# A change to a kernel

A Trainium2 kernel in raw Bass. Each change is traced through the code before it is run; then its result is given, and at the end why.

## The inputs

From the reference program:

~~~python
D_MODEL = 2048
BATCH = 1
SEQ = 256
DEPTH = 1
DEC_BATCH = 8
DEC_SEQ = 4
PAST_LEN = 2048
PAGE_SIZE = 128
GDN_HEADS = 8
GDN_DK = 128
GDN_DV = 128
GDN_CONV = 4
MLSTM_HEADS = 8
MLSTM_DK = 128
MLSTM_DV = 128
D_FF = 5632
FFN_CONV = 3
CHUNK = 64
EPS = 1e-6
GDN_QK = GDN_HEADS * GDN_DK
GDN_V = GDN_HEADS * GDN_DV
GDN_QKV = 2 * GDN_QK + GDN_V
ML_QK = MLSTM_HEADS * MLSTM_DK
ML_V = MLSTM_HEADS * MLSTM_DV
ML_QKV = 2 * ML_QK + ML_V
IN_SIZES = (GDN_QKV, GDN_V, GDN_HEADS, GDN_HEADS, ML_QKV, MLSTM_HEADS, MLSTM_HEADS, ML_V, D_MODEL, D_MODEL)
IN_COLS = sum(IN_SIZES)
kernel_name = 'hybrid_gdn_mlstm_convffn_step'
~~~

The reference program's inputs, by name, type and shape:

~~~text
x_prompt: float32 [1, 256, 2048]
x_sample: float32 [8, 4, 2048]
state_gdn_conv: float32 [1, 8, 3, 3072]
state_gdn_S: float32 [1, 8, 8, 128, 128]
state_ml_C: float32 [1, 8, 8, 128, 128]
state_ml_n: float32 [1, 8, 8, 128]
state_ml_m: float32 [1, 8, 8]
state_ffn_conv: float32 [1, 8, 2, 11264]
norm_mix_w: float32 [1, 2048]
w_in: float32 [1, 2048, 12320]
gdn_conv_w: float32 [1, 4, 3072]
gdn_A_log: float32 [1, 8]
gdn_dt_bias: float32 [1, 8]
gdn_norm_w: float32 [1, 128]
w_branch_a: float32 [1, 1024, 2048]
ml_b_i: float32 [1, 8]
ml_b_f: float32 [1, 8]
w_branch_b: float32 [1, 1024, 2048]
w_out: float32 [1, 2048, 2048]
norm_ffn_w: float32 [1, 2048]
w_up: float32 [1, 2048, 11264]
ffn_conv_w: float32 [1, 3, 11264]
w_down: float32 [1, 5632, 2048]
norm_final_w: float32 [2048]
~~~

## The kernel

This version passes the check below. Parts that the changes do not touch are left out, as marked.

~~~python
import concourse.bass as bass
from concourse import mybir
from concourse.alu_op_type import AluOpType as ALU
from contextlib import ExitStack
P = 128
F32 = mybir.dt.float32
F32R = mybir.dt.float32r
ACT = mybir.ActivationFunctionType
EPS = 1e-6
NEG = -1e30
SIG_MIN = -40.0
EXP_LN = "natural_log_exp_and_others"
# ... lines 13 to 19 left out
class Steps:
    def __init__(self, sem, names):
        self.sem, self.names, self.at = sem, names.split(), 0
        assert len(set(self.names)) == len(self.names)
    def done(self, name):
        assert self.names[self.at % len(self.names)] == name, (name, self.names[self.at % len(self.names)])
        self.at += 1
        return self.sem, 1
    def after(self, name, r=0):
        return self.sem, r * len(self.names) + self.names.index(name) + 1
    def before(self, r):
        return self.sem, r * len(self.names)
# ... lines 32 to 41 left out
def build(nc, a, o):
    D = a["w_in"].shape[1]
    KT = D // P
    TP = a["x_prompt"].shape[1]
    NB, L = a["x_sample"].shape[0], a["x_sample"].shape[1]
    TS = NB * L
    T = TP + TS
    CH = 128
    NCH = TP // CH
    H = a["state_gdn_S"].shape[2]
# ... lines 52 to 56 left out
    GW, FW = GPAD + TP + NB * GS, FPAD + TP + NB * FS
    GV, FV = GW - GPAD, FW - FPAD
# ... lines 59 to 67 left out
    QSCALE = float(P) ** -0.5
    PARTS = [(P, 0, 0), (P, P, 1), (TS, TP, 2)]
# ... lines 70 to 74 left out
    MR = 2 * T + TS + NB
# ... lines 76 to 83 left out
    m_scr = nc.dram_tensor("mlstm_rows", [H, MR], F32, kind="Internal").ap()
    q_gate, q_branch, q_out, q_ffn = 16, 24, 28, 32
# ... lines 86 to 92 stand in the diff
        end = nc.sbuf_usable_end
        top = (nc.sbuf_base + 31) // 32 * 32
        def size_of(shape):
# ... lines 96 to 99 left out
        class Region:
            def __init__(self, at, nbytes):
                self.at, self.end = at, at + nbytes
                assert self.end <= end, (self.end, end)
            def put(self, name, shape, dt=F32):
                n = size_of(shape)
                assert self.at + n <= self.end, (name, self.at + n - self.end)
                t = nc.alloc_sbuf_tensor_at(name, shape, dt, offset=self.at)
                self.at += n
                return t
# ... lines 110 to 112 left out
        b_gq = b_lo + 4 * 4 * P * 4
        n_gq = 37152
# ... lines 115 to 123 left out
        def tiles(name, at, n, dt=F32):
            return nc.alloc_sbuf_tensor_at(name, [P, n, T], dt, offset=at)
        zm = tiles("mqkvo", b_zm, 4 * H)
# ... lines 127 to 143 left out
        mx = Region(b_mx, end - b_mx)
        ident = mx.put("ident", [P, P])
        ones = mx.put("ones", [P, P])
        incl = mx.put("mask_chunk", [P, P])
# ... lines 148 to 153 stand in the diff
        wn = mx.put("norm_w", [P, 3, KT])
        wgn = mx.put("gdn_norm_w_t", [P, 1])
        eps = mx.put("eps_col", [P, 1])
# ... lines 157 to 165 left out
        s1 = Region(b_e, 2 * H * TB)
        g_row, m_row = s1.put("gdn_rows_sb", [H, 3, T]), s1.put("mlstm_rows_sb", [H, MR])
# ... lines 168 to 177 stand in the diff
        gq = [sx.put(f"gdn_qkv{i}", [P, 3, GW]) for i in range(2)]
        sg_at = sx.at
        sg = sx.put("sig", [P, 3 * GV + T])
        s6 = Region(sg_at, size_of([P, 3 * GV + T]))
        rn = s6.put("rn", [P, 2, T])
        sq = s6.put("sq", [P, 2, T])
        qkv = sx.put("qkv", [P, 3, T])
        grow = sx.put("gdn_rows_b", [P, 3, T])
        s2 = Region(sx.at, 4 * TB)
        dec, bd, nt0, psb = (sx.put(n, [P, T]) for n in ("decay", "beta_decay", "nt0", "p_sb"))
        cv = s2.put("conv_out", [P, 3 * GV])
# ... lines 189 to 204 stand in the diff
        ss = sy.put("S_sample", [P, NB, P])
        oldr = sy.put("gdn_old", [P, 3 * H, OLD])
        g_lrow = sy.put("gdn_last_rows", [NR, 3, P])
        s8 = Region(b_scr, n_scr)
        kw, vt = s8.put("kw", [P, 3, P]), s8.put("vt", [P, 3, P + 1])
# ... lines 210 to 215 stand in the diff
        ctn = s8.put("ct_n", [P, P + 1])
        cout = s8.put("C_prompt", [P, P])
# ... lines 218 to 224 stand in the diff
        u_out = s10.put("ffn_last_sel", [P, 8, FPAD * (1 + NB)])
        u_lrow = s10.put("ffn_last_rows", [FPAD * (1 + NB), 2, NG])
# ... lines 227 to 235 left out
        ps = ctx.enter_context(nc.psum_tensor("products", [P, 4, NG], F32))
        pm = ctx.enter_context(nc.psum_tensor("mixer", [P, 4, NG], F32))
        bo, bw, bu = pm[:, 3], ps[:, 2], ps[:, 3]
        def sem(name):
            return ctx.enter_context(nc.semaphore(name))
# ... lines 241 to 248 left out
        stored, ss_out, cs_out = sem("outputs_stored"), sem("S_stored"), sem("C_stored")
        lrow_out, y_out = sem("last_rows_stored"), sem("y_stored")
        st_a = Steps(sem("start_act"), "sq0 sq1 sq2 lnp lns expp exps " + " ".join(f"hi{f}" for f in range(KT)) + " smhi")
        st_d = Steps(sem("start_dve"), "xs0 xs1 xs2 cw nw ns old0 old1 old2 " + " ".join(f"lo{f}" for f in range(KT)) + " smlo")
# ... lines 253 to 280 stand in the diff
        vt_ones, uu_zero = sem("vt_ones_set"), sem("u_pads_zero")
        br_d = Steps(sem("branch_dve"), "s0 s1 lo0 lo1 s2 s3 lo2 lo3")
        ot_t = Steps(sem("out_pe"), "x0 x1 x2 x3")
# ... lines 284 to 304 left out
        def spaced(ap, step):
            return bass.AP(tensor=ap.tensor, offset=ap.offset, ap=list(ap.ap)[:-1] + [[step, NB], [1, L]])
        def one(t, i):
# ... lines 308 to 313 stand in the diff
            eng.nop(nofuse=True)
        def freed(g, m):
            return bank_free, 4 * g + (m + 5)
        def in_place(kind, i, m=3):
            return freed(QUAD_OF[kind, i], m)
# ... lines 319 to 331 left out
        def _(sp):
# ... lines 333 to 434 left out
        def _(pool):
            made = [0]
            def done(instruction):
                made[0] += 1
                instruction.then_inc(consts, 1)
                pool.wait_ge(consts, made[0])
            def keep(t, pattern, base, channel, fill=0.0, op=ALU.is_ge):
                done(pool.affine_select(out=t, in_=t, compare_op=op, fill=fill, base=base,
                                        pattern=pattern, channel_multiplier=channel))
# ... lines 444 to 459 left out
            for k in range(NLEV):
# ... lines 461 to 464 left out
                keep(half, [[-2 * s, P // (2 * s)], [0, s]], 0, 1)
                keep(half, [[2 * s, P // (2 * s)], [0, s]], s - 1, -1)
# ... lines 467 to 472 stand in the diff
                    pool.wait_ge(*prep_d.after("cv23", h - 2))
                    pool.wait_ge(*prep_a.after("c2", h - 2))
                    pool.wait_ge(*prep_p.after("lb", h - 2))
                old = oldr[:].rearrange("p (t h) n -> p h t n", h=H)[:, h]
# ... lines 477 to 483 stand in the diff
                    pool.wait_ge(*prep_t.after("last", h - 1))
                pool.tensor_copy(g_last[:, :, 0:GPAD], g[:, :, TP:TP + GPAD]).then_inc(*prep_p.done("la"))
# ... lines 486 to 492 left out
                pool.tensor_scalar(sg[:, 0:3 * GV], cv[:], SIG_MIN, None, ALU.max).then_inc(*prep_p.done("clamp"))
# ... lines 494 to 496 left out
                pool.tensor_tensor(z[:], z[:], sg[:, 3 * GV:], ALU.mult).then_inc(*prep_p.done("zz"))
# ... lines 498 to 500 left out
                pool.tensor_tensor(sq[:], qkv[:, 0:2], qkv[:, 0:2], ALU.mult).then_inc(*prep_p.done("sq"))
                pool.wait_ge(grow_in, 16 * (h + 1))
                if h >= 2:
                    pool.wait_ge(*scan_d.before(h - 1))
                    pool.wait_ge(*scan_p.before(h - 1))
# ... lines 506 to 513 stand in the diff
                pool.wait_ge(*scan_a.after("vn_s", h))
                if h:
                    pool.wait_ge(*scan_t.before(h))
                else:
# ... lines 518 to 525 stand in the diff
                pool.tensor_tensor(ss[:], ss[:], ec[:, NCH:].unsqueeze(2).to_broadcast([P, NB, P]), ALU.mult)\
                    .then_inc(*scan_p.done("sse"))
                yield 17
                pool.wait_ge(*scan_d.after("go", h))
# ... lines 530 to 540 stand in the diff
                                   ALU.mult).then_inc(*mp.done("cs"))
# ... lines 542 to 592 left out
        def _(act):
# ... lines 594 to 627 left out
            def gates_rows():
# ... lines 629 to 642 left out
                nc.scalar.activation(g_row[:, 2], sp_out[:, 1], ACT.Exp, scale=-1.0).then_inc(*gate_a.done("beta"))
                yield 12
# ... lines 645 to 650 stand in the diff
                yield 15
# ... lines 652 to 667 left out
            def evacuate(t):
                (kind, i), m = ORDER[t // 4], t % 4
                act.wait_ge(blocks, 4 * (t + 1))
                src = ps[:, t % 2, 0:T]
# ... lines 672 to 694 left out
                else:
# ... lines 696 to 698 left out
                    if m == 0 and i == 5:
                        for steps in (scan_d, scan_a, scan_p, scan_t):
                            act.wait_ge(*steps.before(H))
# ... lines 702 to 708 stand in the diff
                act.wait_ge(*old_p.before(h + 1))
                for steps in (prep_d, prep_p, prep_t):
                    act.wait_ge(*steps.before(h))
                for t in range(3):
                    nc.scalar.activation(cv[:, t * GV:(t + 1) * GV], g[:, t, 0:GV], ACT.Copy,
                                         scale=gcw[:, 0, t * H + h:t * H + h + 1]).then_inc(*prep_a.done(f"c{t}"))
# ... lines 715 to 739 left out
                act.wait_ge(*prep_a.after("rn1", h))
                nc.scalar.activation(rn[:], rn[:], ACT.Exp, scale=-0.5).then_inc(*prep_a.done("rn2"))
                yield 10
# ... lines 743 to 759 stand in the diff
                    if l == 1:
                        nc.scalar.activation(psb[0:TS, TP:T], pm[0:TS, 2, TP:T], ACT.Copy).then_inc(*prep_a.done("psb1s"))
                    nc.scalar.activation(psb[:, 0:TP], pm[:, 2, 0:TP], ACT.Copy).then_inc(*prep_a.done(f"psb{l}"))
# ... lines 763 to 765 left out
            def scan(h):
# ... lines 767 to 772 left out
                act.wait_ge(*scan_t.after("T1", h))
# ... lines 774 to 783 stand in the diff
                nc.scalar.activation(sqo[:], bo[:, 0:T], ACT.Square).then_inc(*scan_a.done("sqo"))
# ... lines 785 to 815 left out
            def mlstm(i):
                yield 0
                act.wait_ge(*md_.after("Ds", i))
                nc.scalar.activation(md[:, 0:TP + P], md[:, 0:TP + P], ACT.Exp).then_inc(*ma.done("d1"))
                nc.scalar.activation(md[0:TS, TP + P:], md[0:TS, TP + P:], ACT.Exp).then_inc(*ma.done("d2"))
# ... lines 821 to 832 stand in the diff
                    nc.scalar.activation(cts[:, 4 * half:4 * half + 4].rearrange("p b k -> p (b k)"), bank,
                                         ACT.Copy).then_inc(*ma.done(f"ct{half}"))
# ... lines 835 to 856 left out
                act.wait_ge(*md_.after("ho", i))
                nc.scalar.activation(one(mh_hi, i), mh[:], ACT.Copy).then_inc(*ma.done("hi"))
# ... lines 859 to 865 stand in the diff
                if slot and slot % 4 == 0:
# ... lines 867 to 896 left out
            with act.Fori(0, 4) as i:
# ... lines 898 to 901 left out
                def evacuate(m, done):
                    act.wait_ge(*freed(i + g_out, m))
                    nc.scalar.activation(one(f_hi, 4 * i + m), one(x2, 4 * i + m), ACT.Copy,
                                         scale=wn[:, 1, bass.ds(4 * i + m, 1)]).then_inc(*ot_a.done(f"hi{m}"))
# ... lines 906 to 913 left out
            for c, n in enumerate(CHUNKS):
                def up(i, tail_next):
                    r = i + g0
                    def tap(dst, m, name, offset):
                        act.wait_ge(*freed(2 * i + (g + (offset > 0)), m))
                        nc.scalar.activation(dst[:, m], uu[:, m, 0:FV], ACT.Copy,
                                             scale=fcw[:, 0, bass.ds(4 * r + (m + offset), 1)]).then_inc(*up_a.done(f"{name}{m}"))
# ... lines 921 to 970 left out
        def _(dve):
            tt, tc, ts, stt = nc.vector.tensor_tensor, nc.vector.tensor_copy, nc.vector.tensor_scalar, nc.vector.scalar_tensor_tensor
# ... lines 973 to 985 left out
            nc.vector.tensor_copy(n_s[:].rearrange("p b h -> p (b h)"), pm[:, 0, 256:256 + NB * H]).then_inc(*st_d.done("ns"))
# ... lines 987 to 998 left out
            def g(name, instruction):
                instruction.then_inc(*gate_d.done(name))
                step(gate_d, name)
# ... lines 1002 to 1009 left out
            def gates_rows():
# ... lines 1011 to 1043 left out
                g("gl2", tt(seqd(e_row[:]), seqd(G)[..., L - 1:].to_broadcast([H, NB, L]), seqd(G), ALU.subtract))
                yield 15
# ... lines 1046 to 1052 stand in the diff
                g("b1", tc(b_row[:, 0:CH], cum[1][:, 1, 0:CH]))
                g("b2", ts(b_row[:, CH:TP], cum[1][:, 1, CH:TP], cum[1][:, 1, CH - 1:CH], None, ALU.add))
# ... lines 1055 to 1061 left out
                cm_p, cm_s = cmx[0][:], cmx[1][:]
# ... lines 1063 to 1078 left out
                yield 26
                g("sw1", ts(cm_p[:, 0:TP], c_row[:, 0:TP], mxl[:, 0:1], None, ALU.subtract))
# ... lines 1081 to 1094 stand in the diff
                    if then:
                        step(prep_d, name, h)
# ... lines 1097 to 1113 left out
                cv3, sg3 = cv[:].rearrange("p (t g) -> p t g", t=3), sg[:, 0:3 * GV].rearrange("p (t g) -> p t g", t=3)
# ... lines 1115 to 1141 left out
                def part(t, n, cc):
# ... lines 1143 to 1172 left out
                yield 24
                dve.wait_ge(*prep_t.after("xx6", h))
# ... lines 1175 to 1181 stand in the diff
                dve.wait_ge(*scan_t.after("u0", h))
                dve.wait_ge(ss_out, 32 * h)
# ... lines 1184 to 1192 left out
                d("rs", stt(r_s[:], bw[0:TS, 3 * P:], nbeta[0:TS, 2, h:h + 1], bv[0:TS, 2], ALU.mult, ALU.add))
                yield 16
# ... lines 1195 to 1204 stand in the diff
                yield 19
                dve.wait_ge(*scan_a.after("hi", h))
# ... lines 1207 to 1214 left out
            def mlstm(i):
                def d(name, instruction):
                    instruction.then_inc(*md_.done(name))
# ... lines 1218 to 1256 left out
                dve.wait_ge(*ma.after("so3", i))
                d("ho", tt(mh[:], mh[:], so[:], ALU.mult))
# ... lines 1259 to 1267 stand in the diff
            front(dve, lambda slot: split_lo(0, slot + 3, 4),
                  [Lane(0, gates_rows())] + [Lane(PREP_AT[h], prepare(h)) for h in range(H)]
# ... lines 1270 to 1316 left out
            for c, n in enumerate(CHUNKS):
# ... lines 1318 to 1378 left out
                else:
                    for i in range(4):
                        at = 4 * n * i
# ... lines 1382 to 1389 left out
        def _(pe):
            mm = nc.tensor.matmul
            def turn(out, in_, n):
                return nc.tensor.transpose(out, in_, ident[0:n, 0:n])
# ... lines 1394 to 1414 left out
            def gates_rows():
                yield 2
                pe.wait_ge(*st_d.after("smlo"))
                for k in range(KT):
                    last = product(pm[:, 3, 0:T], sm_hi[:, k], sm_lo[:, k], h_hi[:, k], h_lo[:, k], k == 0, k == KT - 1)
# ... lines 1420 to 1439 stand in the diff
                pe.wait_ge(*prep_d.before(h))
                for t in range(3):
# ... lines 1442 to 1446 left out
                for t in range(2):
                    last = mm(pm[:, t, 0:T], ones[:], sq[:, t], start=True, stop=True)
                last.then_inc(*prep_t.done("norm"))
# ... lines 1450 to 1456 stand in the diff
                    pe.wait_ge(*gate_d.after("nbB"))
                for n, t0, c in PARTS:
                    cc = slice(t0, t0 + n)
# ... lines 1460 to 1466 stand in the diff
                last.then_inc(*prep_t.done("kq"))
                yield 12
                pe.wait_ge(*prep_d.after("xt2", h))
                for n, t0, c in PARTS:
# ... lines 1471 to 1483 stand in the diff
                        cc = slice(t0, t0 + n)
                        last = mm(pm[0:n, 2, cc], nt[0:n, cc], xx[0:n, 0, cc], start=True, stop=True)
# ... lines 1486 to 1488 left out
                    for n, t0, c in parts:
                        cc = slice(t0, t0 + n)
# ... lines 1491 to 1501 left out
                for c in range(NCH):
                    last = mm(pm[0:64, 1, 64 * c:64 * c + 64], psb[64:P, 64 * c:64 * c + 64], xx[64:P, 1, P * c + 64:P * c + P],
# ... lines 1504 to 1510 stand in the diff
                pe.wait_ge(*scan_d.before(h))
                pe.wait_ge(*scan_a.before(h))
# ... lines 1513 to 1524 left out
                mm(bw[:, 2 * P:3 * P], xx[:, 1, c1], rr[:], start=True, stop=True).then_inc(*scan_t.done("T1"))
                yield 6
# ... lines 1527 to 1533 stand in the diff
                mm(bo[:, c1], S[:], qe[:, c1], start=True, stop=False)
# ... lines 1535 to 1563 stand in the diff
                if i == 0:
# ... lines 1565 to 1575 stand in the diff
                mm(pm[0:TS, 2, TP + P:MS], k_t[:, TP:T], q_t[:, TP:T], start=True, stop=True).then_inc(*mt.done("kq"))
                yield 1
                pe.wait_ge(cs_in, 16 * (i + 1))
                for half, bank in enumerate((pm[:, 3], bw)):
                    for b in range(4):
                        last = turn(bank[:, b * P:(b + 1) * P], cs[i % 2][:, 4 * half + b], P)
# ... lines 1582 to 1588 stand in the diff
                    last = mm(pm[:, bank, P:TP], lhs[1], mpt[:, TP:TP + P], start=False, stop=True)
                last.then_inc(*mt.done("num"))
# ... lines 1591 to 1597 left out
                for b in range(NB):
                    cc = slice(b * L, b * L + L)
# ... lines 1600 to 1603 left out
                pe.wait_ge(*md_.after("ns2", i))
# ... lines 1605 to 1613 stand in the diff
                if j == 0:
                    pe.wait_ge(bank_free, t + 3)
                pe.wait_ge(lo_ready, slot + 1)
                for k in range(4):
                    kk = 4 * j + k
# ... lines 1619 to 1623 left out
            def column_tile(q, b0, n, bank, free, x_hi, x_lo, ring, mixer=None, stages=0, b_all=0, n_all=16, x_last=None):
                pe.wait_ge(bank_free, free)
                for j in range(n):
# ... lines 1627 to 1629 left out
                    hi, lo = ring_slot(whi, whi2, b0 + j, ring), ring_slot(wlo, wlo2, b0 + j, ring)
                    for k in range(4):
                        kk = 4 * j + k
# ... lines 1633 to 1648 left out
            with pe.Fori(0, 4) as i:
                for u in range(4):
                    x_hi, x_lo = ((go_hi, go_lo), (mh_hi, mh_lo))[u % 2]
                    pe.wait_ge(bank_free, 8 * i + (4 * g_branch + 2 * u + 2))
                    for j in range(4):
                        pe.wait_ge(lo_ready, 16 * (i + q_branch) + (4 * u + j + 1))
                        for k in range(4):
                            kk = 2 * j + k // 2
# ... lines 1657 to 1737 left out
    one = lambda n: (1, x[0]) + arrays[n].shape[2:]
# ... lines 1739 to 1744 left out
~~~

## The check

Each version is built for the chip and then run in the instruction-level simulator with its race detector on. The run must end, and the outputs must be finite and agree with the reference within bounds. A version can fail by a data race, a semaphore race, a deadlock, NaN or inf, wrong values, a read of memory that it has not written, or a refusal by the build. The simulator fills memory that was never written with NaN and refuses most reads of bytes that still belong to an earlier tile.

## Change 1, to the kernel above

~~~diff
--- before.py
+++ after.py
@@ -86,7 +86,7 @@
     g_gate, g_branch, g_out, g_ffn = 16, 24, 32, 36
     assert len(ORDER) == q_branch
     CHUNKS = [4, 4, 3]
-    N_CONST = 5 + 4 * 2 - 1 + 4 * 6 + 3 + 1
+    N_CONST = 5 + 4 * 2 - 1 + 4 * 6 + 3 + 1 + 9
     N_STORED, N_GROW, N_LROW = 4, 2 * H, 2 * H + 4 * sum(CHUNKS)
     ctx = ExitStack()
     with ctx:
@@ -148,6 +148,7 @@
         incl_s = mx.put("mask_seq", [TS, TS])
         lev = mx.put("mask_level", [P, NLEV, P])
         seq = mx.put("seq_of", [TS, NB])
+        seq2 = mx.put("seq_of_pair", [P, 2])
         gcw = mx.put("gdn_conv_w_t", [P, GC, 3 * H])
         cols = mx.put("token_cols", [P, 5, 3, H])
         nbeta = mx.put("minus_beta", [P, 3, H])
@@ -168,10 +169,11 @@
         sp_in, sp_out = s1.put("sp_in", [H, 3, T]), s1.put("sp_out", [H, 3, T])
         c_row, e_row = s1.put("c_row", [H, T]), s1.put("e_row", [H, T])
         b_row, mmx = s1.put("b_row", [H, T]), s1.put("m_max", [H, T])
-        s1b = Region(b_gq + n_gq - 4224, 4224)
+        s1b = Region(b_gq + n_gq - 1376, 1376)
         mxl, m_new, f_row = s1b.put("m_last", [H, 1 + NB]), s1b.put("m_new", [H, 1 + NB]), s1b.put("b_last", [H, 1 + NB])
         ig = s1b.put("ig", [H, T])
         s1c = Region(b_zm + 24 * TB, 8 * TB)
+        e4, sw4 = s1c.put("e_sample_4", [H, P]), s1c.put("sw_sample_4", [H, P])
         cum = [s1c.put(f"cum{i}", [H, 2, T]) for i in range(2)]
         cmx = [s1c.put(f"cum_max{i}", [H, T]) for i in range(2)]
         sx, sy = Region(b_gq, n_gq), Region(b_scr, n_scr)
@@ -189,16 +191,19 @@
         at_, nt1 = bd, dec
         handed = []
         for par, reg in enumerate((sx, sy)):
-            qe, ke, pt = (reg.put(f"{n}_{par}", [P, T]) for n in ("qe", "ke", "pt"))
+            kq = reg.put(f"ke_qe_{par}", [P, 2, T])
+            ke, qe, pt = kq[:, 0], kq[:, 1], reg.put(f"pt_{par}", [P, T])
             kg, bv = (reg.put(f"{n}_{par}", [P, 3, P]) for n in ("kg", "bv"))
             xx = reg.put(f"x_xt_{par}", [P, 2, T])
             ec = reg.put(f"eg_last_{par}", [P, NCH + NB])
-            handed.append((qe, ke, pt, kg, bv, xx, ec))
-        vnm = sx.put("v_new_by_seq", [TS, NB, P])
+            x4 = reg.put(f"xt_sample_{par}", [TS, P])
+            handed.append((x4, kq, qe, ke, pt, kg, bv, xx, ec))
+        vnm = sx.put("v_new_by_seq", [P, 2, P])
+        k4 = sx.put("k_sample_4", [P, P])
         zt = [sy.put(f"z{i}", [P, T]) for i in range(3)]
         S, rr = sy.put("S", [P, P]), sy.put("resid", [P, P])
         vn = [sy.put(f"v_new{i}", [P, P]) for i in range(2)]
-        ks_s, r_s, vn_s = sy.put("ks_sample", [P, TS]), sy.put("resid_s", [TS, P]), sy.put("v_new_s", [TS, P])
+        ks_s, r_s, vn_s = sy.put("ks_sample", [P, 2, TS]), sy.put("resid_s", [TS, P]), sy.put("v_new_s", [P, P])
         gout, rso = sy.put("gdn_out", [P, T]), sy.put("rs_o", [P, T])
         sqo = rso
         g_last = sy.put("gdn_last_cols", [P, 3, NR])
@@ -210,6 +215,7 @@
         md = s8.put("m_decay", [P, MS])
         mpt = md
         mrow = s8.put("mlstm_rows_b", [P, MR])
+        kv4 = s8.put("kv_sample_4", [P, 2, P])
         qw, prd = s8.put("qw", [P, TS]), s8.put("qw_n", [P, TS])
         so = s8.put("sig_o", [P, T])
         dn, mh = s8.put("den", [P, T]), s8.put("mh", [P, T])
@@ -218,7 +224,7 @@
         cs = [s8.put(f"C_sample{i}", [P, NB, P]) for i in range(2)]
         cts_at = s8.at
         cts = s8.put("Ct_sample", [P, NB, P])
-        km = nc.alloc_sbuf_tensor_at("kw_by_seq", [TS, NB, P], F32, offset=cts_at)
+        km = nc.alloc_sbuf_tensor_at("kw_by_seq", [P, 2, P], F32, offset=cts_at)
         s10 = Region(b_scr, n_scr)
         xg = s10.put("x_group", [P, 3, NG])
         st_rows = s10.put("ffn_old_rows", [NB * FPAD, 2, NG])
@@ -253,28 +259,28 @@
         st_t = Steps(sem("start_pe"), "consts old " + " ".join(f"x{f}" for f in range(KT)) + " small")
         LEVELS = range(1, NLEV)
         old_p = Steps(sem("gdn_old_pool"), "put")
-        prep_a = Steps(sem("prep_act"), "c0 c1 c2 lr sg1 sg2 sg3 d1 d2 rn1 rn2 kg0 kg1 kg2 x0a x0b psb1s "
+        prep_a = Steps(sem("prep_act"), "c0 c1 c2 lr sg1 sg2 sg3 d1 d2 rn1 rn2 kg0 kg1 x0a x0b kg2 psb1s "
                        + " ".join(f"psb{l}" for l in LEVELS) + " psb6")
         prep_d = Steps(sem("prep_dve"), " ".join(f"cv{t}{j}" for j in range(1, GC) for t in range(3))
                        + " clampz qkv1 qkv2 d0 d1 d2 bd1 bd2 k q ke qe bv0 bv1 bv2 at1 at2 n0a n0b xt1 xt2 pt1 pt2 n1a n1b xx1s "
                        + " ".join(f"xx{l} n{l + 1}" for l in LEVELS[:-1]) + " xx5 xx6")
-        prep_p = Steps(sem("prep_pool"), "la lb clamp zz sq ec1 ec2")
-        prep_t = Steps(sem("prep_pe"), "last norm tr kk kq x0 " + " ".join(f"p{l} xx{l}" for l in LEVELS) + " p6 xx6")
+        prep_p = Steps(sem("prep_pool"), "la lb clamp zz sq ec1 ec2 k4 x4")
+        prep_t = Steps(sem("prep_pe"), "last norm tr kk kq x0 trs " + " ".join(f"p{l} xx{l}" for l in LEVELS) + " p6 xx6")
         scan_a = Steps(sem("scan_act"), "vn0 vn1 ks_s vn_s sqo rs1 rs2 hi")
         scan_d = Steps(sem("scan_dve"), "S0 R1 S1 rs go ss1 ss2 lo")
         scan_p = Steps(sem("scan_pool"), "vnm sse goz")
         scan_t = Steps(sem("scan_pe"), "T0 u0 k1 T1 ksS u1 trS TS oS nrm Ss1 Ss2")
-        ma = Steps(sem("mlstm_act"), "d1 d2 kw0 kw1 kw2 v0 v1 ct0 ct1 so1 so2 so3 abs cp hi")
-        md_ = Steps(sem("mlstm_dve"), "so D0 D0b D1 Ds pt1 pt2 qw prs C0 np ns ns2 mx rc h ho cs1 cs2 lo")
-        mp = Steps(sem("mlstm_pool"), "km cs")
+        ma = Steps(sem("mlstm_act"), "d1 d2 kw0 kw1 kw2 v0 ct0 ct1 so1 so2 so3 abs cp hi")
+        md_ = Steps(sem("mlstm_dve"), "so D0 D0b D1 Ds pt1 pt2 qw prs C0 np ns ns2 mx rc h ho cs1 cs2 cs3 cs4 lo")
+        mp = Steps(sem("mlstm_pool"), "kv4 km cs")
         mt = Steps(sem("mlstm_pe"), "ktr vtr kq ct0 ct1 num ns so cp C")
-        gate_a = Steps(sem("gates_act"), "expA abs exp ln beta eG er wi emt fw sw")
+        gate_a = Steps(sem("gates_act"), "expA abs exp ln beta eG er4 er wi emt fw sw")
         DOUBLE = range(7)
         gate_d = Steps(sem("gates_dve"), "ga gb mf mi sp g lf "
                        + " ".join(f"s{k}a s{k}b" + (f" s{k}c s{k}d" if k < 2 else "") for k in DOUBLE)
-                       + " G1 G2 gl1 gl2 colsA colsB nbA nbB b1 b2 b3 c "
+                       + " G1 G2 gl1 gl2 colsA colsB colsE nbA nbB b1 b2 b3 c "
                        + " ".join(f"x{k}a x{k}b" + (f" x{k}c x{k}d" if k < 2 else "") for k in DOUBLE)
-                       + " cm2 z0 mm1 mm2 bl1 bl2 ml1 ml2 mnew negmx wi1 emt fw sw1 sw2 ksc colsC colsD")
+                       + " cm2 z0 mm1 mm2 bl1 bl2 ml1 ml2 mnew negmx wi1 emt fw sw1 sw2 ksc4 ksc colsC colsD colsF")
         gate_t = Steps(sem("gates_pe"), "cols cols2")
         no_t, no_a = Steps(sem("n_pe"), "tr"), Steps(sem("n_act"), "s p")
         br_a = Steps(sem("branch_act"), "sa0 sa1 sb0 sb1 hi0 hi1 sa2 sa3 sb2 sb3 hi2 hi3")
@@ -308,6 +314,10 @@
             return t[:, bass.ds(i, 1)].rearrange("p a t -> p (a t)")
         def m_tiles(i):
             return (zm[:, i + s * H] for s in range(4))
+        def fourfold(ap):
+            return ap.unsqueeze(1).to_broadcast([ap.shape[0], P // TS, TS])
+        def in_four(ap):
+            return ap.rearrange("p (r t) -> p r t", t=TS)
         def to_all(rows, i, n):
             return bass.AP(tensor=rows.tensor, offset=rows.offset + i * n, ap=[[0, P], [1, n]])
         def apart(eng):
@@ -467,6 +477,11 @@
             done(pool.memset(seq[:], 1.0))
             keep(seq[:], [[-L, NB]], 0, 1)
             keep(seq[:], [[L, NB]], L - 1, -1)
+            done(pool.memset(seq2[:], 1.0))
+            for r in range(P // TS):
+                part = seq2[r * TS:(r + 1) * TS]
+                keep(part, [[-L, 2]], -2 * L * r, 1)
+                keep(part, [[L, 2]], 2 * L * r + L - 1, -1)
             assert made[0] == N_CONST
             def put_old(h):
                 if h >= 2:
@@ -477,7 +492,7 @@
                 pool.tensor_copy(seqs3(gq[h % 2][:, :, GPAD + TP:], GS, 0, GPAD),
                                  old.rearrange("p t (b s) -> p t b s", s=GPAD)).then_inc(*old_p.done("put"))
             def prepare(h):
-                ec, g, z = handed[h % 2][-1], gq[h % 2], zt[h % 3]
+                x4, xx, ec, g, z = handed[h % 2][0], *handed[h % 2][-2:], gq[h % 2], zt[h % 3]
                 yield 0
                 pool.wait_ge(*in_place("g", h))
                 if h:
@@ -506,8 +521,17 @@
                 pool.tensor_copy(ec[:, 0:NCH].unsqueeze(2), seqs(grow[:, 1, 0:TP], CH, CH - 1, CH)).then_inc(*prep_p.done("ec1"))
                 pool.tensor_copy(ec[:, NCH:].unsqueeze(2), seqs(grow[:, 1, TP:T], L, L - 1, L)).then_inc(*prep_p.done("ec2"))
                 yield 10
+                pool.wait_ge(*prep_d.after("k", h))
+                if h:
+                    pool.wait_ge(*prep_t.after("trs", h - 1))
+                pool.tensor_copy(in_four(k4[:]), fourfold(qkv[:, 1, TP:T])).then_inc(*prep_p.done("k4"))
                 if 2 <= h + 1 < H:
                     put_old(h + 1)
+                yield 15
+                pool.wait_ge(*prep_d.after("xx1s", h))
+                if h >= 2:
+                    pool.wait_ge(*scan_t.before(h - 1))
+                pool.tensor_copy(in_four(x4[:]), fourfold(xx[0:TS, 1, TP:T])).then_inc(*prep_p.done("x4"))
             def scan(h):
                 ec = handed[h % 2][-1]
                 yield 11
@@ -518,8 +542,8 @@
                     for steps in (gate_d, gate_a, gate_t):
                         pool.wait_ge(*steps.before(1))
                     pool.wait_ge(stored, 32)
-                pool.tensor_tensor(vnm[:], vn_s[:].unsqueeze(1).to_broadcast([TS, NB, P]),
-                                   seq[:].unsqueeze(2).to_broadcast([TS, NB, P]), ALU.mult).then_inc(*scan_p.done("vnm"))
+                pool.tensor_tensor(vnm[:], vn_s[:].unsqueeze(1).to_broadcast([P, 2, P]),
+                                   seq2[:].unsqueeze(2).to_broadcast([P, 2, P]), ALU.mult).then_inc(*scan_p.done("vnm"))
                 yield 13
                 pool.wait_ge(*scan_t.after("oS", h))
                 pool.wait_ge(*prep_p.after("ec2", h))
@@ -530,11 +554,23 @@
                 apart(pool)
                 pool.tensor_tensor(gout[:], gout[:], zt[h % 3][:], ALU.mult).then_inc(*scan_p.done("goz"))
             def mlstm(i):
+                yield -2
+                if i:
+                    pool.wait_ge(*mt.after("vtr", i - 1))
+                else:
+                    for steps in (prep_d, prep_a, prep_t, scan_d, scan_a, scan_t):
+                        pool.wait_ge(*steps.before(H))
+                    pool.wait_ge(ss_out, 32 * H)
+                    pool.wait_ge(lrow_out, 32 * H)
+                pool.wait_ge(*in_place("m", i))
+                kv = zm[:].rearrange("p (s h) t -> p h s t", h=H)[:, i, 1:3, TP:T]
+                pool.tensor_copy(kv4[:].rearrange("p s (r t) -> p s r t", t=TS),
+                                 kv.unsqueeze(2).to_broadcast([P, 2, P // TS, TS])).then_inc(*mp.done("kv4"))
                 yield 5
                 pool.wait_ge(*mt.after("so", i))
                 pool.wait_ge(*ma.after("kw2", i))
-                pool.tensor_tensor(km[:], kw[0:TS, 2].unsqueeze(1).to_broadcast([TS, NB, P]),
-                                   seq[:].unsqueeze(2).to_broadcast([TS, NB, P]), ALU.mult).then_inc(*mp.done("km"))
+                pool.tensor_tensor(km[:], kw[:, 2].unsqueeze(1).to_broadcast([P, 2, P]),
+                                   seq2[:].unsqueeze(2).to_broadcast([P, 2, P]), ALU.mult).then_inc(*mp.done("km"))
                 pool.wait_ge(mrow_in, 16 * (i + 1))
                 c = cs[i % 2]
                 pool.tensor_tensor(c[:], c[:], mrow[:, 2 * T + TS:].unsqueeze(2).to_broadcast([P, NB, P]),
@@ -645,6 +681,8 @@
                 act.wait_ge(*gate_d.after("G2"))
                 nc.scalar.activation(g_row[:, 1], g_row[:, 0], ACT.Exp).then_inc(*gate_a.done("eG"))
                 act.wait_ge(*gate_d.after("gl2"))
+                nc.scalar.activation(in_four(e4[:]), fourfold(e_row[:, TP:T]), ACT.Exp).then_inc(*gate_a.done("er4"))
+                act.wait_ge(*gate_a.after("er4"))
                 nc.scalar.activation(e_row[:], e_row[:], ACT.Exp).then_inc(*gate_a.done("er"))
                 act.wait_ge(*gate_a.after("eG"))
                 act.dma_start(g_scr, g_row[:].rearrange("h r t -> h (r t)")).then_inc(grow_out, 16)
@@ -702,7 +740,7 @@
                     to = one(gates, 4 * i + m)
                 nc.scalar.activation(to, src, ACT.Copy).then_inc(bank_free, 1)
             def prepare(h):
-                qe, ke, pt, kg, bv, xx, ec = handed[h % 2]
+                x4, kq, qe, ke, pt, kg, bv, xx, ec = handed[h % 2]
                 g = gq[h % 2]
                 yield 0
                 act.wait_ge(*in_place("g", h))
@@ -743,17 +781,17 @@
                 act.wait_ge(*prep_t.after("tr", h))
                 if h >= 2:
                     act.wait_ge(*scan_t.before(h - 1))
-                for n, _, c in PARTS:
-                    nc.scalar.activation(kg[0:n, c], pm[0:n, 0, c * P:(c + 1) * P], ACT.Copy,
-                                         scale=cols[0:n, 2, c, h:h + 1]).then_inc(*prep_a.done(f"kg{c}"))
+                for c in range(2):
+                    nc.scalar.activation(kg[:, c], pm[:, 0, c * P:(c + 1) * P], ACT.Copy, scale=cols[:, 2, c, h:h + 1]).then_inc(*prep_a.done(f"kg{c}"))
                 yield 12
                 if h + 1 < H:
                     act.wait_ge(*prep_d.after("qe", h))
                     act.wait_ge(*prep_p.after("ec2", h))
                     act.dma_start(grow[:].rearrange("p r t -> p (r t)"), to_all(g_scr, h + 1, 3 * T)).then_inc(grow_in, 16)
-                act.wait_ge(*prep_t.after("x0", h))
+                act.wait_ge(*prep_t.after("trs", h))
                 nc.scalar.activation(xx[:, 0, 0:TP], pm[:, 1, 0:TP], ACT.Copy).then_inc(*prep_a.done("x0a"))
                 nc.scalar.activation(xx[0:TS, 0, TP:T], pm[0:TS, 1, TP:T], ACT.Copy).then_inc(*prep_a.done("x0b"))
+                nc.scalar.activation(kg[:, 2], pm[:, 1, 3 * P:], ACT.Copy, scale=cols[:, 2, 2, h:h + 1]).then_inc(*prep_a.done("kg2"))
                 for l in LEVELS:
                     yield 2 * l + 11
                     act.wait_ge(*prep_t.after(f"p{l}", h))
@@ -774,10 +812,11 @@
                 nc.scalar.activation(vn[1][:], bw[:, 2 * P:3 * P], ACT.Copy).then_inc(*scan_a.done("vn1"))
                 yield 6
                 act.wait_ge(*scan_t.after("ksS", h))
-                nc.scalar.activation(ks_s[:], bu[:, 2 * P:2 * P + TS], ACT.Copy).then_inc(*scan_a.done("ks_s"))
+                nc.scalar.activation(ks_s[:].rearrange("p r (b t) -> p r b t", t=L),
+                                     bu[:, 2 * P:2 * P + 2 * TS].rearrange("p (b r t) -> p r b t", r=2, t=L), ACT.Copy).then_inc(*scan_a.done("ks_s"))
                 yield 10
                 act.wait_ge(*scan_t.after("TS", h))
-                nc.scalar.activation(vn_s[:], bu[0:TS, 2 * P + TS:3 * P + TS], ACT.Copy).then_inc(*scan_a.done("vn_s"))
+                nc.scalar.activation(vn_s[:], bu[:, 2 * P + 2 * TS:3 * P + 2 * TS], ACT.Copy).then_inc(*scan_a.done("vn_s"))
                 yield 13
                 act.wait_ge(*scan_t.after("oS", h))
                 act.wait_ge(*scan_d.before(h))
@@ -821,12 +860,10 @@
                 yield 1
                 act.wait_ge(*mt.after("ktr", i))
                 act.wait_ge(*mp.before(i))
-                for n, _, c in PARTS:
-                    nc.scalar.activation(kw[0:n, c], pm[0:n, 0, c * P:(c + 1) * P], ACT.Copy,
-                                         scale=cols[0:n, 4, c, i:i + 1]).then_inc(*ma.done(f"kw{c}"))
+                for c in range(3):
+                    nc.scalar.activation(kw[:, c], pm[:, 0, c * P:(c + 1) * P], ACT.Copy, scale=cols[:, 4, c, i:i + 1]).then_inc(*ma.done(f"kw{c}"))
                 act.wait_ge(*mt.after("vtr", i))
-                nc.scalar.activation(vt[:, 0:2, 0:P], pm[:, 1, 0:2 * P].rearrange("p (c n) -> p c n", c=2), ACT.Copy).then_inc(*ma.done("v0"))
-                nc.scalar.activation(vt[0:TS, 2, 0:P], pm[0:TS, 1, 2 * P:3 * P], ACT.Copy).then_inc(*ma.done("v1"))
+                nc.scalar.activation(vt[:, :, 0:P], pm[:, 1, 0:3 * P].rearrange("p (c n) -> p c n", c=3), ACT.Copy).then_inc(*ma.done("v0"))
                 yield 2
                 for half, bank in enumerate((pm[:, 3], bw)):
                     act.wait_ge(*mt.after(f"ct{half}", i))
@@ -859,7 +896,7 @@
                 yield 10
                 act.wait_ge(*ma.after("cp", i))
                 act.dma_start(o["p_C"][0, 0][i], cout[:]).then_inc(cs_out, 16)
-                act.wait_ge(*md_.after("cs2", i))
+                act.wait_ge(*md_.after("cs4", i))
                 act.dma_start(o["s_C"][0][:, i].rearrange("b v k -> v b k"), cs[i % 2][:]).then_inc(cs_out, 16)
             def weights(slot):
                 split_hi(0, slot + 3, 4)
@@ -1046,7 +1083,8 @@
                 dve.wait_ge(*gate_t.after("cols"))
                 col_view = pm[:, 2, 0:9 * H].rearrange("p (q c h) -> p q c h", q=3, c=3)
                 g("colsA", tc(cols[:, 0:3, 0:2], col_view[:, :, 0:2]))
-                g("colsB", tc(cols[0:TS, 0:3, 2], col_view[0:TS, :, 2]))
+                g("colsB", tc(cols[0:TS, 0:2, 2], col_view[0:TS, 0:2, 2]))
+                g("colsE", tc(cols[:, 2, 2], col_view[:, 2, 2]))
                 g("nbA", ts(nbeta[:, 0:2], cols[:, 1, 0:2], -1.0, None, ALU.mult))
                 g("nbB", ts(nbeta[0:TS, 2], cols[0:TS, 1, 2], -1.0, None, ALU.mult))
                 yield 16
@@ -1081,14 +1119,16 @@
                 g("sw2", tt(seqd(cm_p), seqd(c_row[:]), at_seq(mxl), ALU.subtract))
                 yield 29
                 dve.wait_ge(*gate_a.after("sw"))
+                g("ksc4", ts(in_four(sw4[:]), fourfold(cm_p[:, TP:T]), QSCALE, None, ALU.mult))
                 g("ksc", ts(cm_p, cm_p, QSCALE, None, ALU.mult))
                 yield 32
                 dve.wait_ge(*gate_t.after("cols2"))
                 col_view = pm[:, 3, 0:6 * H].rearrange("p (q c h) -> p q c h", q=2, c=3)
                 g("colsC", tc(cols[:, 3:5, 0:2], col_view[:, :, 0:2]))
-                g("colsD", tc(cols[0:TS, 3:5, 2], col_view[0:TS, :, 2]))
+                g("colsD", tc(cols[0:TS, 3, 2], col_view[0:TS, 0, 2]))
+                g("colsF", tc(cols[:, 4, 2], col_view[:, 1, 2]))
             def prepare(h):
-                qe, ke, pt, kg, bv, xx, ec = handed[h % 2]
+                x4, kq, qe, ke, pt, kg, bv, xx, ec = handed[h % 2]
                 q_, k_, v_ = (qkv[:, t] for t in range(3))
                 def d(name, instruction, then=False):
                     instruction.then_inc(*prep_d.done(name))
@@ -1175,7 +1215,7 @@
                 d("xx6", ts(xx[0:64, 1, 0:TP].rearrange("p (c t) -> p c t", c=2)[:, :, 64:],
                             pm[0:64, 1, 0:P].rearrange("p (c t) -> p c t", c=2), -1.0, None, ALU.mult))
             def scan(h):
-                qe, ke, pt, kg, bv, xx, ec = handed[h % 2]
+                x4, kq, qe, ke, pt, kg, bv, xx, ec = handed[h % 2]
                 def d(name, instruction):
                     instruction.then_inc(*scan_d.done(name))
                 yield 1
@@ -1195,10 +1235,9 @@
                 dve.wait_ge(*scan_a.after("rs2", h))
                 dve.wait_ge(*scan_a.before(h))
                 d("go", stt(gout[:], bo[:, 0:T], wgn[:], rso[:], ALU.mult, ALU.mult))
-                dve.wait_ge(*scan_p.after("sse", h))
-                for k, bank, at in ((0, bu, 16), (1, bw, 18)):
-                    if k:
-                        yield at
+                for k, bank, at in ((0, bu, 18), (1, bw, 18)):
+                    yield at
+                    dve.wait_ge(*scan_p.after("sse", h))
                     dve.wait_ge(*scan_t.after(f"Ss{k + 1}", h))
                     half = ss[:, 4 * k:4 * k + 4].rearrange("p b v -> p (b v)")
                     d(f"ss{k + 1}", tt(half, half, bank, ALU.add))
@@ -1259,9 +1298,9 @@
                 yield 8
                 dve.wait_ge(*mt.after("C", i))
                 dve.wait_ge(*mp.after("cs", i))
-                for k, bank in enumerate((pm[:, 3], bw)):
-                    half = cs[i % 2][:, 4 * k:4 * k + 4].rearrange("p b v -> p (b v)")
-                    d(f"cs{k + 1}", tt(half, half, bank, ALU.add))
+                for k, bank in enumerate((pm[:, 3], bw, pm[:, 2], pm[:, 1])):
+                    pair = cs[i % 2][:, 2 * k:2 * k + 2].rearrange("p b v -> p (b v)")
+                    d(f"cs{k + 1}", tt(pair, pair, bank[:, 0:2 * P], ALU.add))
                 yield 9
                 dve.wait_ge(*ma.after("hi", i))
                 d("lo", tt(one(mh_lo, i), mh[:], one(mh_hi, i).bitcast(F32), ALU.subtract))
@@ -1420,20 +1459,22 @@
                 last.then_inc(*st_t.done("small"))
                 yield 14
                 pe.wait_ge(consts, N_CONST)
-                def columns(bank, rows):
+                def columns(bank, rows, last_4):
                     for q, t in enumerate(rows):
                         for n, t0, c in PARTS:
-                            at0 = (3 * q + c) * H
-                            last = turn(bank[0:n, at0:at0 + H], t[:, t0:t0 + n], H)
+                            at0, in_ = (3 * q + c) * H, t[:, t0:t0 + n]
+                            if c == 2 and q == len(rows) - 1:
+                                n, in_ = P, last_4
+                            last = turn(bank[0:n, at0:at0 + H], in_, H)
                     return last
                 pe.wait_ge(*gate_d.after("gl2"))
                 pe.wait_ge(*gate_a.after("er"))
-                columns(pm[:, 2], (g_row[:, 0], g_row[:, 2], e_row[:])).then_inc(*gate_t.done("cols"))
+                columns(pm[:, 2], (g_row[:, 0], g_row[:, 2], e_row[:]), e4[:]).then_inc(*gate_t.done("cols"))
                 yield 31
                 pe.wait_ge(*gate_d.after("ksc"))
-                columns(pm[:, 3], (c_row[:], cmx[0][:])).then_inc(*gate_t.done("cols2"))
+                columns(pm[:, 3], (c_row[:], cmx[0][:]), sw4[:]).then_inc(*gate_t.done("cols2"))
             def prepare(h):
-                qe, ke, pt, kg, bv, xx, ec = handed[h % 2]
+                x4, kq, qe, ke, pt, kg, bv, xx, ec = handed[h % 2]
                 q_, k_, v_ = (qkv[:, t] for t in range(3))
                 yield 1
                 pe.wait_ge(*prep_p.after("lb", h))
@@ -1450,7 +1491,7 @@
                 yield 10
                 pe.wait_ge(*prep_d.after("q", h))
                 for t, src in ((0, k_), (1, v_)):
-                    for n, t0, c in PARTS:
+                    for n, t0, c in PARTS[:2 + t]:
                         last = turn(pm[0:n, t, c * P:(c + 1) * P], src[:, t0:t0 + n], P)
                 last.then_inc(*prep_t.done("tr"))
                 if h == 0:
@@ -1460,7 +1501,7 @@
                     last = mm(pm[0:n, 2, cc], k_[:, cc], k_[:, cc], start=True, stop=True)
                 last.then_inc(*prep_t.done("kk"))
                 yield 11
-                pe.wait_ge(*prep_a.after("kg2", h))
+                pe.wait_ge(*prep_a.after("kg1", h))
                 for n, t0, c in PARTS:
                     cc = slice(t0, t0 + n)
                     last = mm(pm[0:n, 0, cc], k_[:, cc], q_[:, cc], start=True, stop=True)
@@ -1471,13 +1512,15 @@
                     cc = slice(t0, t0 + n)
                     last = turn(pm[0:n, 1, cc], xx[0:n, 1, cc], n)
                 last.then_inc(*prep_t.done("x0"))
+                pe.wait_ge(*prep_p.after("k4", h))
+                turn(pm[:, 1, 3 * P:], k4[:], P).then_inc(*prep_t.done("trs"))
                 for l in LEVELS:
                     yield 2 * l + 11
                     nt = (nt0, nt1)[l % 2]
                     parts = PARTS if l == 1 else PARTS[:2]
                     if l == 1:
                         pe.wait_ge(*prep_d.after("n1b", h))
-                        pe.wait_ge(*prep_a.after("x0b", h))
+                        pe.wait_ge(*prep_a.after("kg2", h))
                     else:
                         pe.wait_ge(*prep_d.after(f"n{l}", h))
                     for n, t0, c in parts:
@@ -1504,7 +1547,7 @@
                               start=True, stop=True)
                 last.then_inc(*prep_t.done("xx6"))
             def scan(h):
-                qe, ke, pt, kg, bv, xx, ec = handed[h % 2]
+                x4, kq, qe, ke, pt, kg, bv, xx, ec = handed[h % 2]
                 c0, c1 = slice(0, P), slice(P, TP)
                 yield 0
                 pe.wait_ge(*prep_d.after("xx6", h))
@@ -1527,7 +1570,7 @@
                 pe.wait_ge(ss_in, 16 * (h + 1))
                 for b in range(NB):
                     cc = slice(TP + b * L, TP + b * L + L)
-                    last = mm(bu[:, 2 * P + b * L:2 * P + (b + 1) * L], ss[:, b], ke[:, cc], start=True, stop=True)
+                    last = mm(bu[:, 2 * P + 2 * b * L:2 * P + 2 * (b + 1) * L], ss[:, b], kq[:, :, cc], start=True, stop=True)
                 last.then_inc(*scan_t.done("ksS"))
                 yield 7
                 pe.wait_ge(*scan_a.after("ks_s", h))
@@ -1535,29 +1578,28 @@
                 mm(bo[:, c1], vn[1][:], pt[:, c1], start=False, stop=True)
                 mm(bu[:, P:2 * P], kg[:, 1], vn[1][:], start=True, stop=True).then_inc(*scan_t.done("u1"))
                 yield 8
-                turn(bw[0:TS, 3 * P:], ks_s[:], P).then_inc(*scan_t.done("trS"))
+                turn(bw[0:TS, 3 * P:], ks_s[:, 0], P).then_inc(*scan_t.done("trS"))
                 yield 10
                 pe.wait_ge(*scan_d.after("rs", h))
-                mm(bu[0:TS, 2 * P + TS:3 * P + TS], xx[0:TS, 1, TP:T], r_s[:], start=True, stop=True).then_inc(*scan_t.done("TS"))
+                pe.wait_ge(*prep_p.after("x4", h))
+                mm(bu[:, 2 * P + 2 * TS:3 * P + 2 * TS], x4[:], r_s[:], start=True, stop=True).then_inc(*scan_t.done("TS"))
                 yield 12
                 pe.wait_ge(*scan_a.after("vn_s", h))
-                mm(bo[:, TP:T], vn_s[:], pt[0:TS, TP:T], start=True, stop=False)
-                for b in range(NB):
-                    cc = slice(TP + b * L, TP + b * L + L)
-                    last = mm(bo[:, cc], ss[:, b], qe[:, cc], start=False, stop=b == NB - 1)
-                last.then_inc(*scan_t.done("oS"))
+                mm(bo[:, TP:T], vn_s[0:TS], pt[0:TS, TP:T], start=True, stop=False)
+                mm(bo[:, TP:T], ident[:], ks_s[:, 1], start=False, stop=True).then_inc(*scan_t.done("oS"))
                 yield 14
                 pe.wait_ge(*scan_a.after("sqo", h))
                 mm(bw[:, 0:T], ones[:], sqo[:], start=True, stop=True).then_inc(*scan_t.done("nrm"))
-                yield 15
+                yield 17
                 pe.wait_ge(*scan_p.after("vnm", h))
-                def sample_update(half, bank):
-                    mm(bank, kg[0:TS, 2], vnm[:, 4 * half:4 * half + 4].rearrange("p b v -> p (b v)"),
-                       start=True, stop=True).then_inc(*scan_t.done(f"Ss{half + 1}"))
-                sample_update(0, bu)
-                yield 17
                 pe.wait_ge(*scan_a.after("rs1", h))
-                sample_update(1, bw)
+                for half in range(2):
+                    for k, bank in enumerate((bu, bw)):
+                        r = slice((2 * k + half) * TS, (2 * k + half + 1) * TS)
+                        last = mm(bank[:, 2 * P * half:2 * P * (half + 1)], kg[r, 2], vnm[r].rearrange("p b v -> p (b v)"),
+                                  start=True, stop=True)
+                        if half:
+                            last.then_inc(*scan_t.done(f"Ss{k + 1}"))
             def mlstm(i):
                 q_t, k_t, v_t = (one(zm, s * H + i) for s in range(3))
                 yield 0
@@ -1565,11 +1607,12 @@
                     for steps in (prep_d, prep_a, scan_d, scan_a, scan_p):
                         pe.wait_ge(*steps.before(H))
                 pe.wait_ge(*in_place("m", i))
+                pe.wait_ge(*mp.after("kv4", i))
                 pe.wait_ge(*md_.before(i))
                 pe.wait_ge(*ma.before(i))
                 for src, bank, name in ((k_t, 0, "ktr"), (v_t, 1, "vtr")):
-                    for n, t0, c in PARTS:
-                        last = turn(pm[0:n, bank, c * P:(c + 1) * P], src[:, t0:t0 + n], P)
+                    for c, in_ in enumerate((src[:, 0:P], src[:, P:TP], kv4[:, bank])):
+                        last = turn(pm[:, bank, c * P:(c + 1) * P], in_, P)
                     last.then_inc(*mt.done(name))
                 mm(pm[:, 2, 0:TP], k_t[:, 0:P], q_t[:, 0:TP], start=True, stop=True)
                 mm(pm[:, 2, TP:TP + P], k_t[:, P:TP], q_t[:, P:TP], start=True, stop=True)
@@ -1582,7 +1625,7 @@
                     last.then_inc(*mt.done(f"ct{half}"))
                 yield 3
                 pe.wait_ge(vt_ones, 1)
-                pe.wait_ge(*ma.after("v1", i))
+                pe.wait_ge(*ma.after("v0", i))
                 pe.wait_ge(*md_.after("pt2", i))
                 for bank, lhs in ((0, (vt[:, 0, 0:P], vt[:, 1, 0:P])), (1, (ones[:], ones[:]))):
                     mm(pm[:, bank, 0:TP], lhs[0], mpt[:, 0:TP], start=True, stop=False)
@@ -1605,9 +1648,10 @@
                 turn(bu[:, 2 * P:3 * P], ctn[:, 0:P], P).then_inc(*mt.done("cp"))
                 yield 7
                 pe.wait_ge(*mp.after("km", i))
-                for half, bank in enumerate((pm[:, 3], bw)):
-                    last = mm(bank, vt[0:TS, 2, 0:P], km[:, 4 * half:4 * half + 4].rearrange("p b k -> p (b k)"),
-                              start=True, stop=True)
+                pe.wait_ge(*ma.after("abs", i))
+                for k, bank in enumerate((pm[:, 3], bw, pm[:, 2], pm[:, 1])):
+                    r = slice(k * TS, (k + 1) * TS)
+                    last = mm(bank[:, 0:2 * P], vt[r, 2, 0:P], km[r].rearrange("p b k -> p (b k)"), start=True, stop=True)
                 last.then_inc(*mt.done("C"))
             def weights(slot):
                 t, j = slot // 4, slot % 4
~~~

### Trace

1. Hunks in order.
- `N_CONST` +9; `seq2` [128,2] in `mx`.
- `s1b` shrinks to 1376 B; `e4`, `sw4` [8,128] go first in `s1c`.
- `kq` merges `ke` and `qe`; new `x4`, `k4`, `kv4`; `vnm` and `km` become [128,2,128]; `ks_s` [128,2,32]; `vn_s` [128,128].
- Steps lists: new `k4 x4 trs kv4 er4 colsE ksc4 colsF cs3 cs4`, `kg2` moved, `v1` gone.
- Pool: builds `seq2`, copies `k4`, `x4`, `kv4`.
- Act, DVE: 128-partition evacuations; four `cs` adds from `pm[:,3]`, `bw`, `pm[:,2]`, `pm[:,1]`.
- PE: `trs` into `pm[:,1,384:512]`; wider `ksS` and `TS`; `oS` through `ident`; `Ss` and `C` as K=32 row tiles.

2. Constants. TS=32, T=288, TP=256, P//TS=4. New `done` calls: one memset plus 4×2 `keep` = 9, matching `+ 9`.

3. Is `seq2` right? It should be 1 at partition p=32r+t, column j, when t//4 = 2r+j. The first `keep` has value ch − 4j − 8r ≥ 0. The second has 8r + 3 + 4j − ch ≥ 0. With ch relative to the slice start, r=0 gives t 0..3 for j=0, and r=3, j=1 gives t 28..31, as required. With ch absolute, r=1 would need 8 ≤ ch−4j ≤ 11 for ch in 32..63, so the mask would be all zero and `s_S`, `s_C` wrong. The Trainium skill does not say which channel index `affine_select` uses on a slice starting at partition 32. This stays open. Starts 0/32/64/96 are quadrant aligned, and each `done` waits on its own increment.

4. Space. `s1b`: `ig` is 288×4 = 1152 B, plus three [8,9] rows of 36 B. Rounded to 64 B each, the total is 1344 ≤ 1376. `s1c` has 8×1152 = 9216 B. It uses 2×512 + 2×2304 + 2×1152 = 7936 B. In `sx`, `vnm` drops from 4096 to 1024 B, while `x4` and `k4` add 1024 B. `sy` grows by 512 + 128 B and `s8` by 1024 B. `n_scr` is left out, so those totals cannot be formed.

5. Does moving things in `sx` collide with `s1b`? `s1b` is now the last 1376 B of the `sx` range. `sx` shrank by a net 2048 B from at most 37152, so it ends at or below 35104. `s1b` starts at 35776, so `k4` lies clear of it.

6. Steps order. Act prepare issues kg0 kg1, x0a x0b kg2, matching the list. Pool prepare issues ec2, k4, x4. PE issues x0, trs. DVE gates issue colsB colsE, ksc4 ksc, colsD colsF. Act gates issue eG, er4, er. All match, so the `done` asserts hold.

7. `er4` reads `e_row` before the in-place `er`, and `act.wait_ge(*gate_a.after("er4"))` separates them. `ksc4` goes through `g`, which calls `step` after each instruction. PE waits on `er` and `ksc`, whose counts include the earlier `er4` and `ksc4`. `colsE` reads `col_view[:,2,2]`, which `turn(bank[0:P,...], e4, H)` writes on all 128 partitions.

8. `k4`. The write waits on `prep_d "k"` (h) and `trs` (h−1). Its read of `qkv[:,1]` must finish before DVE rewrites `qkv` for h+1. Act's prepare(h+1) waits `prep_p.before(h+1)`, which covers `k4` and `x4`, and the `qkv` write depends on Act's convolution. That chain orders it.

9. Bank `pm[:,1]`. `trs` follows `x0` on PE, in columns 384:512, while `x0` uses 0:288. Act's `x0a`, `x0b` and `kg2` all wait for `trs`, so no PE write overlaps them. The next PE write, at level 1, now waits on `kg2`. `kq` into `pm[:,0]` waits on `kg1`, the last Act reader of that bank.

10. `x4` reads `xx[0:32,1,256:288]` after `xx1s`. Later levels use `PARTS[:2]`, so the sample part is final. The write waits `scan_t.before(h-1)`, past `TS` of h−2 in the same parity. DVE rewrites that `xx` in prepare(h+2), which lies behind `prep_p.before(h+1)` through Act. PE `TS` waits on `x4`.

11. Bank `bu` in scan. `ksS` for b=0 writes columns 256:264, and for b=7 312:320, each as (r,t). The Act view `"p (b r t) -> p r b t"` agrees. `TS` writes 320:448 with M=128, and `vn_s` reads all of it. `oS` opens with `start=True` on `bo[:,256:288]` and then adds `ident.T @ ks_s[:,1]`, which is Sᵀ·qe as before. `ks_s` is rewritten only after `ksS` of h+1, which follows `oS` in matmul order.

12. The `Ss` loop by hand:
- half 0, k 0: rows 0:32 into `bu[:,0:256]`.
- half 0, k 1: rows 64:96 into `bw[:,0:256]`.
- half 1, k 0: rows 32:64 into `bu[:,256:512]`.
- half 1, k 1: rows 96:128 into `bw[:,256:512]`.

Values: bank k, half gives sequences 4k+2·half+j, and `ss[:,4k:4k+4]` matches.

13. Are the two writers of one bank ordered? Row tiles 0 and 32 both write `bu` on all four quadrants, and row tiles 64 and 96 both write `bw`. The Trainium skill, "PSUM — Partial Sum Buffer", states that different row tiles may not access one bank at the same time, that software must synchronise them, and that such writes raise the collision error. "TensorE: Matmul & The Clock Gate" states that matmuls on distinct row groups run concurrently, starting a few ns apart. The loop holds no `wait_ge`. Only half 1 increments `Ss1`/`Ss2`. The single matmul between the two `bu` writes belongs to a third row group and holds nothing back. Disjoint columns do not help, since the collision is per bank × quadrant. This is an unordered PSUM bank conflict, first at h=0.

14. Other conflicts at `Ss`. `bu` was last read by Act `vn_s`, covered through Pool `vnm`. `bw` was last read by `rs1`, which is waited on. DVE `ss1` on `bu` starts after `Ss1`, while the remaining matmul writes `bw`.

15. mLSTM. `kv4` for i=0 waits on every scan and prep lane plus `ss_out` and `lrow_out` before reusing `b_scr`. `scan_p` and `prep_p` are absent from that list but precede DVE `lo` and PE `TS`. Later trips wait on `vtr` (i−1). `C` uses four row tiles into four different banks, so the conflict of step 13 does not arise there. The new use of `pm[:,2]` and `pm[:,1]` waits on `abs`. DVE readers such as `pt2` precede `num`, and the `mx`, `rc`, `h` lines are left out. PE's next trip waits `md_.before(i)`, which includes `cs4`.

16. Weighing. The build asserts and counts agree. The channel index in step 3 could give wrong values, but the printed lines do not settle it. The row-tile writes into `bu` and `bw` (step 13) carry no wait on any schedule and occur in the first scan, before any output is compared. The contrast with `C`, which uses four banks, marks them as the fault. The forecast is a PSUM bank conflict reported as a data race.

Verdict before the run: it fails with a data race (chance of passing: 30 in 100).

### Result

The version failed with a data race.

~~~text
PsumBankConflict: PSUM bank conflict (core 0): PE WRITE(products) and the earlier PE WRITE(products) both use PSUM bank 3, partitions 0-31, and nothing orders them: the earlier instruction is PE instruction #986 and engine PE is only synchronized with PE instructions through #971. PSUM collision: two Tensor Engine matmuls from different row tiles (stationary operands at SBUF partitions 0 and 32, tiling mode 32x128) write the same PSUM bank quadrant (partitions 0-127 and 0-127) without ordering. The PE array runs different row tiles of one tiling mode concurrently; on trn2 this is NRT error 1004 (PSUM_COLLISION) at 4 or more fp32 columns per matmul and silently wrong sums at 1-2 columns.
Prior Instruction I-11684 :  PE Matmult wait:S[scan_act]>=6 out=[dt.float32@products_set+1536:[[2048, 128], [1, 256]]] in=[dt.float32@v_new_by_seq_143_set:[[256, 32], [1, 256]], dt.float32@kg_0_131_set+256:[[384, 32], [1, 128]]] start_tensor_calc=True stop_tensor_calc=True tile_size=(32, 128) tile_position=(0, 0) 
Current Instruction I-11686 :  PE Matmult out=[dt.float32@products_set+1792:[[2048, 128], [1, 256]]] in=[dt.float32@v_new_by_seq_143_set+8192:[[256, 32], [1, 256]], dt.float32@kg_0_131_set+12544:[[384, 32], [1, 128]]] start_tensor_calc=True stop_tensor_calc=True tile_size=(32, 128) tile_position=(32, 0)  update:S[scan_pe]++1
~~~

## Trying a fix

Step 13 found this. I-11684 is half 0, k 0, row tile 0; I-11686 is half 1, k 0, row tile 32. Both write `bu`, PSUM bank 3 of `products`. The tiles in `bw` repeat it, so one counted wait between the halves has to cover both pairs.

~~~diff
--- before.py
+++ after.py
@@ -270,5 +270,5 @@
         scan_d = Steps(sem("scan_dve"), "S0 R1 S1 rs go ss1 ss2 lo")
         scan_p = Steps(sem("scan_pool"), "vnm sse goz")
-        scan_t = Steps(sem("scan_pe"), "T0 u0 k1 T1 ksS u1 trS TS oS nrm Ss1 Ss2")
+        scan_t = Steps(sem("scan_pe"), "T0 u0 k1 T1 ksS u1 trS TS oS nrm Ss0 Ss1 Ss2")
         ma = Steps(sem("mlstm_act"), "d1 d2 kw0 kw1 kw2 v0 ct0 ct1 so1 so2 so3 abs cp hi")
         md_ = Steps(sem("mlstm_dve"), "so D0 D0b D1 Ds pt1 pt2 qw prs C0 np ns ns2 mx rc h ho cs1 cs2 cs3 cs4 lo")
@@ -1595,10 +1595,12 @@
                 pe.wait_ge(*scan_a.after("rs1", h))
                 for half in range(2):
+                    if half:
+                        pe.wait_ge(*scan_t.after("Ss0", h))
                     for k, bank in enumerate((bu, bw)):
                         r = slice((2 * k + half) * TS, (2 * k + half + 1) * TS)
                         last = mm(bank[:, 2 * P * half:2 * P * (half + 1)], kg[r, 2], vnm[r].rearrange("p b v -> p (b v)"),
                                   start=True, stop=True)
-                        if half:
-                            last.then_inc(*scan_t.done(f"Ss{k + 1}"))
+                        if half or k:
+                            last.then_inc(*scan_t.done(f"Ss{half * (k + 1)}"))
             def mlstm(i):
                 q_t, k_t, v_t = (one(zm, s * H + i) for s in range(3))
~~~

`Ss0` sits on the second matmul of half 0, and matmuls complete in program order, so its wait covers row tiles 0 and 64 before 32 and 96 start. The names are issued as Ss0, Ss1, Ss2, and `after` and `before` recount themselves. No space changes and no circular wait appears. The remaining risk is a hidden second fault: the channel index of `seq2`, the left-out `n_scr`, or the mLSTM banks reused by `C`. Chance of passing: 72 in 100.

The patched version passed the check.

The run confirms that ordering half 0 before half 1 removes the conflict and shows no second fault; it was not run on a chip. The patch cures the fault. "has to cover both pairs" is too strong: a separate wait per bank would also do. The shared `Ss0` also holds row tile 32 in `bu` behind row tile 64 in `bw`, giving up that overlap. The two tiles of each half may still overlap.

## Why change 1 failed

The rule is stated by the message and by the Trainium skill, "PSUM — Partial Sum Buffer": matmuls from different row tiles of one tiling mode may not write one bank quadrant without software synchronisation.

In the original kernel, `sample_update` took `kg[0:TS, 2]` both times, one row tile, with one matmul per bank.

A chip would be harmed: at 256 fp32 columns, message and skill page both give error 1004 for such a collision (not run on a chip).

The trace in hindsight. Step 13 decided it, from the loop run in step 12; the message's `scan_act>=6` is `rs1` at h=0, as forecast.

Step 3's doubt is settled for the simulator only: the patched version leaves the `seq2` lines as they were and its values agree with the reference, so the channel index counts from the slice start. It was no second fault. Step 15's "every scan and prep lane" is too wide: `kv4` waits on six of the eight lanes, and `scan_p` and `prep_p` are not among them, as its next sentence allows.

Several steps rested on left-out lines: the 64 B rounding in step 4 (`size_of`), the body of `step` in step 7, the `qkv` write chain in step 8, and `scan_p` preceding `lo` in step 15.

To carry over. When a change slices matmul operands at partitions 0, 32, 64 and 96 to run row tiles side by side, list the bank and quadrants that each tile writes. Two row tiles of one tiling mode in one bank quadrant need something that orders them, such as a semaphore wait or an explicit drain, or separate banks, even at disjoint columns.
